# A change to a kernel

A Trainium2 kernel in raw Bass. Each change is traced through the code before it is run; then its result is given, and at the end why.

## The inputs

From the reference program:

~~~python
D_MODEL = 2048
BATCH = 1
SEQ = 256
DEPTH = 2
D_FOURIER = D_MODEL // 2
FOURIER_GROUPS = 8
FOURIER_GROUP_DIM = D_FOURIER // FOURIER_GROUPS
V_HEAD_DIM = 128
D_ATTN = D_MODEL // 2
N_HEADS = D_ATTN // V_HEAD_DIM
QK_NOPE_DIM = 128
QK_ROPE_DIM = 64
QK_HEAD_DIM = QK_NOPE_DIM + QK_ROPE_DIM
Q_LORA_RANK = D_MODEL // 4
KV_LORA_RANK = D_MODEL // 8
D_MIX = D_FOURIER + D_ATTN
IN_SPLITS = (D_FOURIER, D_FOURIER, Q_LORA_RANK, KV_LORA_RANK, QK_ROPE_DIM, D_ATTN)
D_IN = sum(IN_SPLITS)
ROPE_THETA = 10000.0
Q_BLOCK = 128
NORM_EPS = 1e-6
DEEPNORM_ALPHA = (2 * DEPTH) ** 0.25
DEEPNORM_BETA = (8 * DEPTH) ** -0.25
EPS = 1e-6
POOL_WINDOWS = (2, 4, 8, 16)
POOL_GROUPS = len(POOL_WINDOWS)
POOL_WIDTH = D_MODEL // 2
POOL_GC = POOL_WIDTH // POOL_GROUPS
DSA_HEADS = 16
DSA_HEAD_DIM = 64
DSA_WIDTH = DSA_HEADS * DSA_HEAD_DIM
IDX_HEADS = 16
IDX_DIM = 64
DSA_MAX_TOPK = 256
SWA_Q_HEADS = 32
SWA_KV_HEADS = 4
SWA_HEAD_DIM = 64
SWA_WIDTH = SWA_Q_HEADS * SWA_HEAD_DIM
def setup_inputs(seed=0):
    out = dict(first_inputs(seed))
    for name, value in second_inputs(seed + 1).items():
        if name != "x":
            out[name + "_2"] = value
    return out
def setup_inputs(seed=0):
    import zlib
    import numpy as np
    out = dict(_drawn_inputs(seed))
    spreads = {}
    factors = {'b_ada': 4.751,
     'q_norm': 8.0,
     'w_q_b': 3.031,
     'kv_norm': 8.0,
     'even_norm_2': 3.85,
     'even_pool_scale_2': 8.0,
     'even_q_gain_2': 8.0,
     'even_k_gain_2': 8.0,
     'odd_norm_2': 8.0,
     'odd_q_gain_2': 8.0,
     'odd_k_gain_2': 8.0,
     'odd_sinks_2': 34.63}
    for name, (base, spread) in spreads.items():
        noise = np.random.default_rng([zlib.crc32(name.encode()), seed]).standard_normal(out[name].shape)
        drawn = base * np.exp(spread * noise) if base else spread * noise
        out[name] = jnp.asarray(drawn.astype(out[name].dtype))
    for name, factor in factors.items():
        out[name] = (out[name] * factor).astype(out[name].dtype)
    return out
~~~

## The kernel

This version passes the check below. Parts that the changes do not touch are left out, as marked.

~~~python
import math
from collections import Counter
from contextlib import ExitStack
import numpy as np
import concourse.bass as bass
from concourse import mybir
F32 = mybir.dt.float32
F32R = mybir.dt.float32r
I32 = mybir.dt.int32
ALU = mybir.AluOpType
ACT = mybir.ActivationFunctionType
AX = mybir.AxisListType
D = 2048
# ... lines 14 to 27 left out
QT, QR, KN, VV, KR, UU, PP, PT, LAT, FM = 0, 2048, 3072, 5120, 7168, 7424, 9472, 10496, 11520, 13056
# ... lines 29 to 36 left out
class Free:
    def __init__(self, bufs):
        self.free = [(b, ()) for b in bufs]
    def get(self):
        return self.free.pop(0)
    def put(self, b, *signals):
        self.free.append((b, signals))
class Plan:
# ... lines 45 to 64 left out
        self.h_hi = [None] * KT
# ... lines 66 to 77 left out
    def tick(self, name, by=1):
        self.count[name] += by
        return (name, self.count[name])
    def step(self, kind, **s):
        self.order.append((kind, s))
        return s
# ... lines 84 to 90 left out
    def round(self):
        while self.queued and len(self.active) < WINDOW:
            self.active.append(self.queued.pop(0))
        for g in list(self.active):
            try:
                next(g)
            except StopIteration:
                self.active.remove(g)
    def drain(self, done=None):
# ... lines 100 to 109 left out
    def now(self, bufs):
        while not bufs.free:
            self.round()
        return bufs.get()
# ... lines 114 to 119 left out
    def prep(self, job):
        slot, free = self.stgs.get()
        while not self.starting and slot >= NSTG:
            self.retired.extend(free)
            slot, free = self.stgs.get()
        job["slot"] = slot
        ld = self.tick(f"landed{slot}", 16 * len(job["src"]))
        job["ld"] = ld
        self.step("load", slot=slot, src=job["src"], free=free)
        if job["mode"] == "split":
            hi, hfree = self.his.get()
            job["hi"] = hi
            a, b = self.tick("hi"), self.tick("lo")
            self.step("split", slot=slot, n=job["n"], hi=hi, ld=ld, hfree=hfree, hi_done=a)
            job["split"] = b
        elif job["mode"] == "ada":
            job["dve"](job)
# ... lines 137 to 149 stand in the diff
                self.prep(job)
                held.append(job)
            weights += fill
            if 2 <= i < n + 2 and self.jobs[i - 2]["mode"] == "pe":
# ... lines 154 to 170 stand in the diff
            src, at = [], 0
            for (w, c0, m) in cols:
                src.append((at, m, w, 2 * q, c0))
                at += m
# ... lines 175 to 183 stand in the diff
                self.stgs.put(job["slot"], tok)
# ... lines 185 to 197 stand in the diff
        for q in range(nq):
            def body(job, q=q):
                free = ()
                if q == 0:
                    g["pair"], free = self.pairs.get()
                tok = self.tick("mm")
                self.step("direct", q=q, nk=nk, pair=g["pair"], free=free, ld=job["ld"], split=job.get("split"), lat=Tk["lat"],
                          hi=job.get("hi"), slot=job["slot"], units=units, base=base)
                if split:
                    self.his.put(job["hi"], tok)
                self.stgs.put(job["slot"], tok)
                g["mm"] = tok
            def done():
                free = post(g["pair"], g["mm"])
                self.pair_put(g["pair"], *free)
            self.jobs.append(dict(mode="split" if split else "raw", src=src(q), n=sum(x[1] for x in src(q)), mm=body, pre=pre if q == 0 else None,
                                  post=done if q == nq - 1 else None))
    def ada(self, l, c0, n):
        st, out = {}, []
        per = 1024 // n
        for q in range(KT // per):
            def body(job, q=q):
                free = ()
                if q == 0:
                    st["a"], free = self.accs.get()
# ... lines 223 to 300 left out
    def ln(self, x, post=None):
# ... lines 302 to 315 left out
    def post_norm(self, l):
        tk = [self.tick("post_norm") for _ in range(4)]
# ... lines 318 to 329 left out
    def gate_post(self, l, blocks):
        def post(pair, mm):
            if blocks[-1] == KT - 1:
                self.y_split(range(2, 6), mm)
                return lambda: gate(pair, mm)
            free = gate(pair, mm)
            if blocks[0] == 8:
                self.y_early = [self.y_split((q,), (("sm_mm", self.count["sm_mm"]), ("pw_mm", self.count["pw_mm"]),
                                                    ("idx_mm", self.count["idx_mm"]), ("fw_mm", self.count["fw_mm"]),
                                                    ("fs_mm", self.count["fs_mm"])), l) for q in range(2)]
            return free
        def gate(pair, mm):
            free = []
            for j in range(2):
                b0 = blocks[2 * j]
                self.drain(lambda: self.z[b0] is not None and self.z[b0 + 1] is not None)
# ... lines 346 to 352 left out
        return post
    def y_split(self, qs, last, early=None):
        c = None
        for q in qs:
            hh, c = self.tick("h_hi"), self.tick("h_lo")
            self.step("y_split", q=q, y=[self.y[2 * q], self.y[2 * q + 1]], last=last if early is not None else (last,), hh=hh,
                      early=early)
            if early is None:
                self.h[2 * q] = self.h[2 * q + 1] = c
        return c
    def y_rest(self):
        self.drain()
        self.pbuf.free = [f for f in self.pbuf.free if f[0] != 3]
        self.later()
        c = self.y_split((6, 7), None)
        self.z_free = c
# ... lines 369 to 380 stand in the diff
                    self.step("out", tmp=i, tfree=ifree, gate=self.gate[g], prod=a, sum=x, **s)
                    self.gate_free[g] = a
                    self.tmps.put(i, x)
                    self.x[t, g] = st
                elif l == 2:
                    i, ifree = self.now(self.tmps)
                    sq = self.tick("sumsq")
                    self.step("out", tmp=i, tfree=ifree, done=a, **s)
                    self.tmps.put(i, sq)
                    self.x[t, g] = sq
                else:
                    self.step("out", done=a, **s)
                    self.x[t, g] = a
            return free
        return post
    def w_out(self, l, w):
        for g in range(4):
            def late(g=g):
                if g == 0:
                    self.y_rest()
                    if l < 2:
                        self.ln_in = self.tick("ln_landed", 32)
                        self.step("ln_load", l=l, scores=("score_mm", self.count["score_mm"]))
# ... lines 404 to 410 stand in the diff
        def begin():
            arf.extend(self.ar)
            Tk["fm"] = self.tick("fm_landed", 16)
            self.step("mla_begin", l=l, free=tuple(arf))
        def raw_post(first, n):
            def post(pair, mm):
                free = []
                if l == 0 and first == 0:
                    arf.extend(self.retired)
                    arf.extend(t for slot, toks in self.stgs.free for t in toks if slot >= NSTG)
                for b in range(n):
                    c, a = self.tick("raw"), self.tick("raw_sq")
                    self.step("raw_out", pair=pair, b=b, o=(first + b) * S, mm=mm, free=tuple(arf), raw=c)
                    Tk["sq", first + b], Tk["raw", first + b] = a, c
                    free += [c]
                if first == 4:
                    a = self.tick("kr_out")
                    self.step("kr_out", pair=pair, mm=mm, free=tuple(arf))
                    free.append(a)
                    self.start(rope(KR, a, "kr"))
                    self.start(latents())
                return free
            return post
# ... lines 434 to 474 left out
        def u_post(j):
            def post(pair, mm):
                a = self.tick("u_out")
                self.step("u_out", pair=pair, mm=mm, j=j, free=tuple(arf))
                Tk["u", j] = a
                for g in range(4 * j, 4 * j + 4):
                    self.start(fourier(g))
                return [a]
# ... lines 483 to 518 left out
        def q_post(g):
            def post(pair, mm):
                a, c = self.tick("q_out"), self.tick("qr_out")
                self.step("q_out", pair=pair, mm=mm, g=g, free=tuple(arf))
                Tk["q", 2 * g] = Tk["q", 2 * g + 1] = a
                self.start(rope(QR + g * S, c, ("qr", g)))
                return [a, c]
# ... lines 526 to 534 left out
        def kv_post(g):
            def post(pair, mm):
                a, c = self.tick("k_out"), self.tick("v_out")
                self.step("kv_out", pair=pair, mm=mm, g=g, free=tuple(arf), lat=Tk["lat"])
                Tk["k", 2 * g] = Tk["k", 2 * g + 1] = a
                Tk["v", g] = c
                self.start(heads(2 * g))
                if g == 3:
                    self.pbuf.put(3, mm)
                return [a, c]
# ... lines 545 to 598 left out
    def softmax_heads(self, kind, h, Tk, qtok, ktok, ttok, rq, mask, zb):
# ... lines 600 to 602 left out
        mm = self.tick("sm_mm")
        self.step("sm_mm", layer=kind, h=h, banks=[b0, b1], free=[f0, f1], q=qtok, k=ktok)
        yield
        L, nm, nmx, ss, es, ex, d = ([None, None] for _ in range(7))
# ... lines 607 to 638 left out
        mm = self.tick("sv_mm")
# ... lines 640 to 649 left out
        mm = None
# ... lines 651 to 673 left out
    def k_norm(self, parts, sq, raw, gq, gk, Tk, second=False):
# ... lines 675 to 703 left out
    def even(self):
# ... lines 705 to 712 left out
        def iq_post(j):
            def post(pair, mm):
                for m in range(2):
                    Tk["iq", 2 * j + m] = self.tick("iq_out")
                self.step("iq_out", pair=pair, mm=mm, dst=IQ + 4 * j * S, free=tuple(arf), sig="iq_out")
                return [Tk["iq", 2 * j + 1]]
# ... lines 719 to 738 left out
        def scores():
            last = None
            while ("k", 0) not in Tk or "iw" not in Tk:
                yield
            for h in range(0, 16, 2):
# ... lines 744 to 747 left out
                L, a = [None, None], [None, None]
# ... lines 749 to 754 left out
                for n in range(2):
# ... lines 756 to 758 left out
                    last = c
# ... lines 760 to 768 left out
        def q_post(j):
            def post(pair, mm):
                for m in range(2):
                    a = self.tick("q2_out")
                    Tk["q", 4 * j + 2 * m] = Tk["q", 4 * j + 2 * m + 1] = a
                self.step("iq_out", pair=pair, mm=mm, dst=Q2 + 4 * j * S, free=tuple(arf), sig="q2_out")
                return [a]
# ... lines 776 to 778 left out
        def p_post(j):
            def post(pair, mm):
                free = [x for f in self.accs.free for x in f[1]]
                a = self.tick("p_out")
                self.step("p_out", pair=pair, mm=mm, j=j, free=free)
                Tk["p", j] = a
                for g in (2 * j, 2 * j + 1):
                    self.start(pooling(g))
                return [a]
# ... lines 788 to 815 left out
    def odd(self):
# ... lines 817 to 833 left out
        def q_post(j):
            def post(pair, mm):
                for m in range(2):
                    a = self.tick("q3_out")
                    Tk["q", 4 * j + 2 * m] = Tk["q", 4 * j + 2 * m + 1] = a
                self.step("iq_out", pair=pair, mm=mm, dst=IQ + 4 * j * S, free=tuple(arf), sig="q3_out")
                self.start(self.head_rinv(4, IQ + 4 * j * S, {("q", k): Tk["q", 4 * j + k] for k in range(4)}, 80 + 16 * j, qr[j]))
                self.start(heads(j))
                return [a]
# ... lines 843 to 886 left out
    def whole(self):
# ... lines 888 to 890 left out
        first, rest = self.jobs[0:24], self.jobs[24:]
# ... lines 892 to 905 left out
        for q in range(4):
            held = [first[8 * g + 2 * q + i] for g in range(3) for i in range(2)]
# ... lines 908 to 933 left out
        for c0 in (2 * D, 2 * D + 1024):
            ex += self.ada(0, c0, 1024)
        for c0 in (0, 1024, D, D + 1024):
# ... lines 937 to 944 left out
        for c0 in (2 * D, 2 * D + 1024):
# ... lines 946 to 961 left out
def unit(kind, bk, off, c0, n=128, t=0):
    return dict(kind=kind, bk=bk, off=off, c0=c0, n=n, t=t)
A4 = [unit("A", j // 2, (j % 2) * S, j * 128) for j in range(4)]
B2 = [unit("B", t, 0, 0, 512, t) for t in range(2)]
UQ = [unit("A", 0, 0, 0), unit("A", 0, S, 128), unit("A", 1, 0, 256)]
UKV3 = [unit("A", 0, n * S, n * 128) for n in range(2)] + [unit("B", 1, t * S, 256, 256, t) for t in range(2)]
UKV = [unit("A", 0, 0, 0), unit("A", 0, S, 256), unit("B", 1, 0, 128, 256, 0), unit("B", 1, S, 128, 256, 1)]
class Queue:
    def __init__(self, eng):
        self.eng, self.passed = eng, {}
    def wait_ge(self, signal):
        if signal is None:
            return
        name, v = signal
        if self.passed.get(name, 0) < v:
            self.passed[name] = v
            self.eng.wait_ge(SEM[name], v)
    def wait_all(self, signals):
        for s in signals:
            self.wait_ge(s)
SEM = {}
def build(nc, A):
    with ExitStack() as ctx:
        def sb(name, shape, dt=F32):
            return ctx.enter_context(nc.sbuf_tensor(name, shape, dt))
        plan = Plan().whole()
        names = sorted(plan.count)
        names += ["x_landed", "c_landed", "const_landed", "brw_landed", "rows_landed", "pos_landed", "rel_landed",
                  "scr_landed", "out_landed", "c_mm", "c_tanh", "c_act", "ca", "cz", "set_mm", "rope_arg", "rope_tab",
                  "bias_mm", "ve", "ae"]
        SEM.clear()
        for n in names:
            SEM[n] = ctx.enter_context(nc.semaphore(n))
        with ExitStack() as same:
            stg = [same.enter_context(nc.sbuf_tensor(f"stg{i}", [128, 2, 512], F32)) for i in range(NSTG)]
            AR = same.enter_context(nc.sbuf_tensor("AR", [128, 14080], F32))
        wlo = [sb(f"wlo{i}", [128, 2, 512], F32R) for i in range(NSTG)]
        ARL = sb("ARL", [128, 14080], F32R)
        whi = [sb(f"whi{i}", [128, 2, 512], F32R) for i in range(NSPLIT)]
        X = sb("X", [128, 2, D])
# ... lines 1002 to 1005 left out
        ZL = sb("ZL", [128, KT, S], F32R)
# ... lines 1007 to 1036 left out
        PM = [ctx.enter_context(nc.psum_tensor(f"PM{i}", [128, 512], F32)) for i in range(4)]
# ... lines 1038 to 1042 left out
        weights = {f"w_ada{l}": A["w_ada"][l] for l in range(2)}
# ... lines 1044 to 1050 left out
        def sm(o, n):
            return SM[:, o:o + n]
# ... lines 1053 to 1083 left out
        def upper(h):
            return slice(64 * (h % 2), 64 * (h % 2) + 64)
        const, vec, rope_tab = ("const_landed", 160), ("vec", 1), ("rope_tab", 2)
        c_in = ("c_landed", 32)
        def sync(e):
            q = Queue(e)
            e.dma_start(ROWS[0:16, :], A["c"].rearrange("a (k p) -> (a k) p", p=128)).then_inc(SEM["c_landed"], 16)
            e.dma_start(IDN[:, :], cst[:, 0:128]).then_inc(SEM["c_landed"], 16)
            for t in range(2):
                e.dma_start(X[:, t, :], A["x"][0, t * 128:(t + 1) * 128, :]).then_inc(SEM["x_landed"], 16)
            for kind, s in plan.order:
                if kind == "load":
                    slot = s["slot"]
                    q.wait_all(s["free"])
                    for (at, n, w, k, c0) in s["src"]:
                        if n <= 512:
                            dst = stg[slot][:, :, at:at + n]
                            src = weights[w][k * 128:(k + 2) * 128, c0:c0 + n].rearrange("(k p) n -> p k n", p=128)
                        else:
# ... lines 1103 to 1108 stand in the diff
            q = Queue(e)
            e.dma_start(BRW[:, :], A["b_ada"].rearrange("l (b p) -> (l b) p", p=128)).then_inc(SEM["brw_landed"], 16)
            for dst, src in (
                    (ROT[:, :], cst[:, 128:256]), (TRI[:, :], cst[:, 256:384]), (SWP[:, :], cst[:, 4736:4864]),
                    (HLF[:, :], cst[:, 4864:5056]), (CSS[:, :, :], cst[:, 384:896].rearrange("p (t n) -> p t n", t=2)),
                    (CF[:, :, :], cst[:, 1408:1664].rearrange("p (t n) -> p t n", t=2)), (IB[:, :], cst[:, 1664:1667]),
                    (AR[0:32, 0:384], cst[0:32, 4224:4608]), (AR[0:32, 2560:2944], cst[0:32, 3203:3587]), (ONE[:, :], cst[:, 4608:4736])):
                e.dma_start(dst, src).then_inc(SEM["const_landed"], 16)
            for place, n, src in (("qn", 8, A["q_norm"]), ("kvn", 4, A["kv_norm"]), ("ps", 8, A["even_pool_scale_2"]),
                                  ("en", 16, A["even_norm_2"]), ("on", 16, A["odd_norm_2"])):
                at = PLACE[place]
                e.dma_start(ROWS[at:at + n, :], src.rearrange("l (b p) -> (l b) p", p=128)).then_inc(SEM["rows_landed"], 16)
            for name in ("even_q_gain_2", "even_k_gain_2", "odd_q_gain_2", "odd_k_gain_2"):
                at = PLACE[name]
                for h in range(2):
                    src = cst[0:1, 4608:4672] if name.startswith("even") and h == 0 else A[name]
                    e.dma_start(ROWS[at:at + 1, 64 * h:64 * h + 64], src).then_inc(SEM["rows_landed"], 16)
            e.dma_start(AR[0:1, 512:768].bitcast(I32), A["positions"]).then_inc(SEM["pos_landed"], 16)
            e.dma_start(AR[0:32, 384:416], A["rel_bias_2"]).then_inc(SEM["rel_landed"], 16)
            e.dma_start(SNK[:, :], bass.AP(A["odd_sinks_2"].tensor, 0, [[0, 128], [1, 32]])).then_inc(SEM["rel_landed"], 16)
# ... lines 1129 to 1131 left out
            for kind, s in plan.order:
                if kind == "setup":
                    q.wait_ge(("buckets", 1))
                    e.dma_start(scr[0:32, :], AR[0:32, 896:1280]).then_inc(SEM["scr_landed"], 16)
                    q.wait_ge(("buckets", 2))
                    e.dma_start(scr[32:64, :], AR[0:32, 2560:2944]).then_inc(SEM["scr_landed"], 16)
                elif kind == "mla_begin":
                    q.wait_all(s["free"])
                    e.dma_start(ar(FM, 1024).rearrange("p (g d) -> p g d", g=8),
                                A["w_fmix"][s["l"]].rearrange("g c d -> c g d")).then_inc(SEM["fm_landed"], 16)
                elif kind == "ln_load":
                    q.wait_ge(s["scores"])
                    for o, v in ((0, A["ln_g"]), (D, A["ln_b"])):
                        src = bass.AP(v.tensor, s["l"] * D, [[0, 128], [1, D]])
                        e.dma_start(ar(o, D), src).then_inc(SEM["ln_landed"], 16)
                elif kind == "even_begin":
# ... lines 1148 to 1150 left out
                    e.dma_start(GT[:, :].rearrange("p (g n) -> p g n", g=8),
                                A["even_pool_w_2"][0].rearrange("g (c p) d -> p (g c) d", p=128)).then_inc(SEM["pw_landed"], 16)
                    q.wait_ge(("scr_landed", 32))
                    toeplitz(ar(T0, 4096), 0, 16)
                elif kind == "toep_windowed":
                    q.wait_ge(s["pool"])
                    toeplitz(GT[:, :], 48, 8)
                    for n in range(4):
# ... lines 1159 to 1165 stand in the diff
        def tensor(e):
            q = Queue(e)
            q.wait_ge(c_in)
            e.transpose(PB[0][:, 0:16], ROWS[0:16, :], IDN[0:16, 0:16]).then_inc(SEM["c_mm"], 1)
            def mm(out, l, r, start, stop):
                return e.matmul(out, l, r, start=start, stop=stop, skip_group_check=True)
            for kind, s in plan.order:
                if "bank" in s and kind != "setup":
                    B = PB[s["bank"]]
                if kind == "mm":
                    q.wait_all(s["free"])
                    q.wait_ge(s["split"])
                    H, L = whi[s["hi"]], wlo[s["slot"]]
                    ins = None
                    for kk in range(2) if s["h_hi"] else ():
                        k = 2 * s["q"] + kk
                        q.wait_ge(s["h_hi"][kk])
                        opened = set()
                        for u in s["units"]:
                            b = PM[2 * s["pair"] + u["bk"]]
                            first = k == 0 and u["bk"] not in opened
                            opened.add(u["bk"])
                            for W in (H, L):
                                w = W[:, kk, u["c0"]:u["c0"] + u["n"]]
                                if u["kind"] == "A":
                                    mm(b[0:u["n"], u["off"]:u["off"] + S], w, Hh[:, k, :], first and W is H, False)
                                else:
                                    tk = slice(u["t"] * 128, u["t"] * 128 + 128)
                                    mm(b[:, u["off"]:u["off"] + u["n"]], Hh[:, k, tk], w, first and W is H, False)
                    for kk in range(2) if s["h_hi"] else ():
                        k = 2 * s["q"] + kk
                        q.wait_ge(s["h"][kk])
                        for u in s["units"]:
                            b = PM[2 * s["pair"] + u["bk"]]
                            w = H[:, kk, u["c0"]:u["c0"] + u["n"]]
                            if u["kind"] == "A":
                                ins = mm(b[0:u["n"], u["off"]:u["off"] + S], w, Hl[:, k, :], False, k == KT - 1)
                            else:
# ... lines 1204 to 1210 stand in the diff
                        for u in s["units"]:
                            b = PM[2 * s["pair"] + u["bk"]]
                            first = k == 0 and u["bk"] not in opened
                            opened.add(u["bk"])
                            wh, wl = (W[:, kk, u["c0"]:u["c0"] + u["n"]] for W in (H, L))
                            if u["kind"] == "A":
                                out = b[0:u["n"], u["off"]:u["off"] + S]
                                mm(out, wh, xh[:, kk, :], first, False)
                                mm(out, wh, xl[:, kk, :], False, False)
                                ins = mm(out, wl, xh[:, kk, :], False, k == KT - 1)
                            else:
                                out = b[:, u["off"]:u["off"] + u["n"]]
                                tk = slice(u["t"] * 128, u["t"] * 128 + 128)
                                mm(out, xh[:, kk, tk], wh, first, False)
                                mm(out, xh[:, kk, tk], wl, False, False)
                                ins = mm(out, xl[:, kk, tk], wh, False, k == KT - 1)
                    ins.then_inc(SEM["mm"], 1)
                elif kind == "direct" and s["split"] is None:
# ... lines 1229 to 1231 left out
                    W = stg[s["slot"]]
                    ins = None
                    for kk in range(2):
                        k = 2 * s["q"] + kk
                        opened = set()
                        for u in s["units"]:
                            b = PM[2 * s["pair"] + u["bk"]]
                            first = k == 0 and u["bk"] not in opened
# ... lines 1240 to 1249 left out
                elif kind == "direct":
                    q.wait_all(s["free"])
                    q.wait_ge(s["split"])
                    q.wait_ge(s["lat"])
                    H, L = whi[s["hi"]], wlo[s["slot"]]
                    ins = None
                    for kk in range(2):
                        k = 2 * s["q"] + kk
                        opened = set()
                        for u in s["units"]:
                            b = PM[2 * s["pair"] + u["bk"]]
                            first = k == 0 and u["bk"] not in opened
                            opened.add(u["bk"])
                            at = s["base"] + k
                            xh, xl = ARL[:, LAT + at * S:LAT + (at + 1) * S], ZL[:, 10 + at, :]
                            wh, wl = (W[:, kk, u["c0"]:u["c0"] + 128] for W in (H, L))
                            out = b[:, u["off"]:u["off"] + 256]
                            last = k == s["nk"] - 1
# ... lines 1268 to 1271 left out
                            else:
                                wh, wl = (bass.AP(a.tensor, a.offset, [list(a.ap[0]), [256, 2], [1, 128]]) for a in (wh, wl))
                                xh, xl = (x[:, u["t"] * 128:u["t"] * 128 + 128] for x in (xh, xl))
# ... lines 1275 to 1278 left out
                elif kind == "adap":
                    q.wait_all(s["free"])
                    q.wait_ge(("cz", 1))
# ... lines 1282 to 1324 left out
                elif kind == "setup":
# ... lines 1326 to 1328 left out
                    e.transpose(b1[:, 0:NV], ROWS[0:NV, :], IDN[0:NV, 0:NV]).then_inc(SEM["set_mm"], 1)
# ... lines 1330 to 1332 left out
                    e.matmul(b2[0:32, 0:384], AR[0:32, 384:416], AR[0:32, 0:384], start=True, stop=True).then_inc(SEM["set_mm"], 1)
                    q.wait_all(s["free"][2])
                    q.wait_ge(("rope_arg", 1))
                    e.matmul(b3[:, 0:S], ONE[0:1, :], AR[0:1, 1280:1536], start=True, stop=True).then_inc(SEM["set_mm"], 1)
# ... lines 1337 to 1351 left out
                elif kind == "lat_sum":
# ... lines 1353 to 1355 left out
                    for (first, nb, col) in ((0, 4, 0), (4, 2, 2)):
                        for t in range(2):
                            for k in range(nb):
                                q.wait_ge(s["sq"][first + k])
# ... lines 1360 to 1441 left out
                elif kind == "smt_mm":
                    q.wait_ge(s["d"])
                    q.wait_all(s["free"])
                    L = rbuf(s["buf"])
# ... lines 1446 to 1510 left out
        def scalar(e):
            q = Queue(e)
            q.wait_ge(("c_mm", 1))
            e.activation(CA[:, :], PB[0][:, 0:16], ACT.Tanh, scale=0.5).then_inc(SEM["c_tanh"], 1)
            def act(out, x, f=ACT.Copy, **k):
                return e.activation(out, x, f, **k)
            for kind, s in plan.order:
# ... lines 1518 to 1526 left out
                elif kind == "adap_out":
                    q.wait_ge(s["mm"])
                    q.wait_all(s["free"])
                    act(acc_of(dict(a=s["a"], n=512), 0), B[:, :]).then_inc(SEM["adap_out"], 1)
# ... lines 1531 to 1535 left out
                elif kind == "setup":
                    for n, T in enumerate((SIN, COS)):
                        q.wait_ge(("rope_arg", 2 + n))
                        act(T[:, :], T[:, :], ACT.Sin).then_inc(SEM["rope_tab"], 1)
                elif kind == "trans":
# ... lines 1541 to 1554 left out
                    if s["q"] == 0:
# ... lines 1556 to 1566 left out
                        ins.then_inc(SEM["h_hi"], 1)
                    else:
                        q.wait_ge(s["aff"])
                        q.wait_ge(s["h_free"])
                        act(Hh[:, 2 * s["q"]:2 * s["q"] + 2, :], two(TMP[s["tmp"]][:, :])).then_inc(SEM["h_hi"], 1)
                elif kind == "xn":
                    cols = slice(512 * s["c"], 512 * s["c"] + 512)
                    q.wait_ge(s["ready"])
# ... lines 1575 to 1580 left out
                elif kind == "post_norm" and s["l"] == 0:
                    q.wait_ge(s["z_free"])
                    q.wait_ge(s["out"][1])
                    act(XN[:, 0, :], X[:, 0, :], accum_out=sm(s["sum"], 1)).then_inc(SEM["pn_sum"], 1)
                    q.wait_ge(s["summed"])
                    act(sm(s["nm"], 1), sm(s["sum"], 1), scale=-1.0 / D).then_inc(SEM["pn_mean"], 1)
                    q.wait_ge(s["mean"])
                    act(XN[:, 0, :], X[:, 0, :], ACT.Square, bias=sm(s["nm"], 1), accum_out=sm(s["sq"], 1)).then_inc(SEM["pn_sq"], 1)
                elif kind == "post_norm":
                    q.wait_ge(s["z_free"])
                    for n in range(4):
                        t, cols = n // 2, slice(1024 * (n % 2), 1024 * (n % 2) + 1024)
                        q.wait_ge(s["out"][n])
                        act(XN[:, t, cols], X[:, t, cols], ACT.Square, accum_out=sm(s["ss"] + n, 1)).then_inc(SEM["sumsq"], 1)
# ... lines 1595 to 1598 left out
                elif kind == "y_split":
                    sl = slice(2 * s["q"], 2 * s["q"] + 2)
                    q.wait_all(s["y"])
                    q.wait_all(s["last"])
                    act(y_place(s, 0), Z[:, sl, :]).then_inc(SEM["h_hi"], 1)
                elif kind == "out" and s["l"] == 2:
                    t, g = s["t"], s["g"]
                    q.wait_ge(s["done"])
# ... lines 1607 to 1609 left out
                elif kind == "raw_out":
                    q.wait_ge(s["raw"])
# ... lines 1612 to 1666 left out
                elif kind == "sm_exp":
                    q.wait_ge(s["nmx"])
                    L = rbuf(s["buf"])
# ... lines 1670 to 1725 left out
        def vector(e):
            q = Queue(e)
            own = [0]
            def seen(ins):
                own[0] += 1
                ins.then_inc(SEM["ve"], 1)
                return ("ve", own[0])
            def stt(out, in0, scalar, in1, op0, op1):
                return e.scalar_tensor_tensor(out=out, in0=in0, scalar=scalar, in1=in1, op0=op0, op1=op1)
            def rsqrt(v, y, t, ready, last="ve"):
                q.wait_ge(ready)
                a = seen(e.tensor_scalar(y.bitcast(I32), v.bitcast(I32), -0.5, 1597463007.0, ALU.mult, ALU.add))
                for i in range(3):
                    q.wait_ge(a)
                    a = seen(e.tensor_tensor(t, y, y, ALU.mult))
                    q.wait_ge(a)
                    a = seen(stt(t, t, -0.5, v, ALU.mult, ALU.mult))
                    q.wait_ge(a)
                    ins = stt(y, t, 1.5, y, ALU.add, ALU.mult)
                    if i == 2 and last != "ve":
                        ins.then_inc(SEM[last], 1)
# ... lines 1747 to 1752 stand in the diff
            q.wait_ge(a)
            e.tensor_scalar(CA[:, :], CA[:, :], 0.5, None, ALU.mult).then_inc(SEM["ca"], 1)
            q.wait_ge(z)
            q.wait_ge(("ca", 1))
            e.tensor_copy(CZ[:, :, 0], CA[:, :]).then_inc(SEM["cz"], 1)
            def setup(s):
                b1, b2, b3 = (PB[b] for b in s["bank"])
                q.wait_ge(("set_mm", 1))
                e.tensor_copy(VEC[:, 0:NV], b1[:, 0:NV]).then_inc(SEM["vec"], 1)
                q.wait_ge(("pos_landed", 16))
                e.tensor_copy(AR[0:1, 1280:1536], AR[0:1, 512:768].bitcast(I32)).then_inc(SEM["rope_arg"], 1)
                q.wait_ge(("set_mm", 2))
                e.tensor_copy(AR[0:32, 896:1280], b2[0:32, 0:384]).then_inc(SEM["buckets"], 1)
                e.tensor_tensor(AR[0:32, 2560:2944], AR[0:32, 2560:2944], b2[0:32, 0:384], ALU.add).then_inc(SEM["buckets"], 1)
                q.wait_ge(("set_mm", 3))
# ... lines 1768 to 1772 left out
                for n, (dst, shift) in enumerate(((SIN, 0.0), (COS, 0.25))):
# ... lines 1774 to 1778 left out
                    a = seen(stt(ar(2304, S), ar(2048, S), -C1, ar(1536, S), ALU.mult, ALU.add))
                    for c in (C2, C3):
                        q.wait_ge(a)
                        a = seen(stt(ar(2304, S), ar(2048, S), -c, ar(2304, S), ALU.mult, ALU.add))
# ... lines 1783 to 1785 left out
                    e.tensor_scalar(dst[:, :], dst[:, :], -3.1415925, None, ALU.max).then_inc(SEM["rope_arg"], 1)
            def meanvar(s, last, ready):
                mv, v = sm(s["mv"], 4), sm(s["v"], 2)
                q.wait_ge(ready)
                for t in range(2):
# ... lines 1791 to 1797 stand in the diff
                if "pair" in s:
                    P0, P1 = PM[2 * s["pair"]], PM[2 * s["pair"] + 1]
                if kind == "split":
                    n = s["n"]
                    q.wait_ge(s["hi_done"])
                    q.wait_ge(s["ld"])
                    e.tensor_tensor(wlo[s["slot"]][:, :, 0:n], stg[s["slot"]][:, :, 0:n], whi[s["hi"]][:, :, 0:n].bitcast(F32),
                                    ALU.subtract).then_inc(SEM["lo"], 1)
                elif kind == "ada":
                    q.wait_ge(s["ld"])
                    q.wait_ge(("ca", 1))
                    q.wait_all(s["free"])
                    for i in range(s["per"]):
# ... lines 1811 to 1813 left out
                        else:
                            q.wait_ge(s["prev"][i])
                            ins = stt(acc_of(s, i), staged(s, i), CA[:, k:k + 1], acc_of(s, i), ALU.mult, ALU.add)
# ... lines 1817 to 1842 left out
                elif kind == "trans":
                    T = TMP[s["tmp"]]
                    if s["q"] % 2 == 0:
# ... lines 1846 to 1850 left out
                        for kk in range(2):
                            k = 2 * s["q"] + kk
                            out, pin = T[:, kk * S:(kk + 1) * S], B[:, kk * S:(kk + 1) * S]
# ... lines 1854 to 1860 left out
                    sl = slice(2 * s["q"], 2 * s["q"] + 2)
# ... lines 1862 to 1865 left out
                elif kind == "ln":
                    mv, v, y = sm(s["mv"], 4), sm(s["v"], 2), sm(s["y"], 2)
                    q.wait_ge(s["x"])
                    for t in (1,) if s["post"] else (0, 1):
                        for g in range(4):
                            a = seen(e.bn_stats(STA[:, t, g, :], X[:, t, g * 512:(g + 1) * 512]))
                    if s["post"]:
                        p = s["post"]
                        q.wait_ge(a)
                        a = seen(e.bn_aggr(mv[:, 2:4], STA[:, 1, :, :]))
                        q.wait_ge(p["squared"])
# ... lines 1877 to 1883 stand in the diff
                    stt(sm(s["nb"], 1), mv[:, 2:3], -1.0, y[:, 1:2], ALU.mult, ALU.mult).then_inc(SEM["nb"], 1)
                elif kind == "rms":
                    v, y = sm(s["v"], 2), sm(s["y"], 2)
                    ss = SS2[:, :] if s["ss"] is None else sm(s["ss"], s["nss"])
                    q.wait_ge(s["sst"])
# ... lines 1889 to 1895 stand in the diff
                    q.wait_ge(s["ready"])
                    q.wait_ge(s["z_free"])
                    if s["how"] == "rms":
                        ins = e.tensor_scalar(out, x, y, None, ALU.mult)
                    elif s["nm"] is None:
                        ins = e.tensor_scalar(out, x, sm(s["mv"], 1), y, ALU.subtract, ALU.mult)
                    else:
                        ins = e.tensor_scalar(out, x, sm(s["nm"], 1), y, ALU.add, ALU.mult)
                    ins.then_inc(SEM["xn0"], 1)
                elif kind == "post_norm":
                    a = meanvar(s, "ve", s["x"])
                    mv, y = sm(s["mv"], 4), sm(s["y"], 2)
                    q.wait_ge(s["ln"])
                    for t in range(2):
                        q.wait_ge(a)
                        b = seen(stt(X[:, t, :], X[:, t, :], mv[:, 2 * t:2 * t + 1], ar(0, D), ALU.subtract, ALU.mult))
                        q.wait_ge(b)
                        for o in (0, 1024):
                            x = X[:, t, o:o + 1024]
                            stt(x, x, y[:, t:t + 1], ar(D + o, 1024), ALU.mult, ALU.add).then_inc(SEM["post_norm"], 1)
                elif kind == "gate":
# ... lines 1917 to 1919 left out
                    stt(T[:, :], T[:, :], 1.0, pb[:, :], ALU.add, ALU.mult).then_inc(SEM["gate_in"], 1)
                    q.wait_ge(s["pr"])
                    q.wait_all(s["z"])
                    stt(zz, T[:, :], 0.5, zz, ALU.mult, ALU.mult).then_inc(SEM["gate_y"], 1)
                elif kind == "y_split":
                    sl = slice(2 * s["q"], 2 * s["q"] + 2)
                    q.wait_ge(s["hh"])
                    q.wait_all(s["last"])
                    q.wait_all(s["y"])
                    e.tensor_tensor(y_place(s, 1), Z[:, sl, :], y_place(s, 0).bitcast(F32), ALU.subtract).then_inc(SEM["h_lo"], 1)
                elif kind == "out":
# ... lines 1931 to 1933 left out
                    if s["l"] < 2:
# ... lines 1935 to 1940 left out
                        stt(x, x, ALPHA, T[:, :], ALU.mult, ALU.add).then_inc(SEM["out_x"], 1)
# ... lines 1942 to 1945 left out
                elif kind == "raw_out":
# ... lines 1947 to 1949 left out
                    e.tensor_copy(ar(RAW + s["o"], S), (P0, P1)[b // 2][:, (b % 2) * S:(b % 2 + 1) * S]).then_inc(SEM["raw"], 1)
                elif kind == "rope":
                    T, dst = TMP[s["tmp"]], ar(s["dst"], S)
                    q.wait_ge(s["mm"])
                    q.wait_ge(rope_tab)
# ... lines 1955 to 1974 left out
                elif kind == "lat":
                    q.wait_ge(s["mm"])
                    q.wait_ge(vec)
                    for k in range(6):
                        g = PLACE["qn"] + 4 * s["l"] + k if k < 4 else PLACE["kvn"] + 2 * s["l"] + k - 4
                        o = 0 if k < 4 else S
                        q.wait_ge(s["raw"][k])
                        stt(ar((RAW if s["l"] else LAT) + k * S, S), ar(RAW + k * S, S), VEC[:, g:g + 1], B[:, o:o + S], ALU.mult, ALU.mult).then_inc(
# ... lines 1983 to 2008 left out
                elif kind == "score_max":
# ... lines 2010 to 2012 left out
                    e.tensor_scalar(sm(s["nm"], 2), sm(s["m"], 2), -SC, None, ALU.mult).then_inc(SEM["score_max"], 1)
# ... lines 2014 to 2021 left out
                elif kind == "sm_max":
                    h, layer, L = s["h"], s["layer"], rbuf(s["buf"])
# ... lines 2024 to 2049 left out
                elif kind == "sm_prob":
                    L, ss = rbuf(s["buf"]), sm(s["ss"], 2)
# ... lines 2052 to 2067 left out
                elif kind == "rinv":
                    n, v = s["n"], s["v"]
                    q.wait_ge(s["ry"])
                    e.tensor_scalar(RIW[:, v:v + n], sm(s["y"], n), 0.125, None, ALU.mult).then_inc(SEM["rinv"], 1)
# ... lines 2072 to 2085 left out
                elif kind == "kn":
                    k, g1, g2 = ar(s["ko"], S), s["g1"], s["g2"]
                    q.wait_ge(s["mm"])
                    q.wait_ge(s["raw"])
# ... lines 2090 to 2103 left out
                elif kind == "idx_acc":
                    h, L, acc = s["h"], rbuf(s["buf"]), ar(SCO, 384)
                    q.wait_ge(s["a"])
                    q.wait_ge(s["iw"])
                    q.wait_ge(s["last"])
# ... lines 2109 to 2116 left out
                elif kind == "top_tri":
                    q.wait_ge(s["last"])
# ... lines 2119 to 2224 left out
~~~

## The check

Each version is built for the chip and then run in the instruction-level simulator with its race detector on. The run must end, and the outputs must be finite and agree with the reference within bounds. A version can fail by a data race, a semaphore race, a deadlock, NaN or inf, wrong values, a read of memory that it has not written, or a refusal by the build. The simulator fills memory that was never written with NaN and refuses most reads of bytes that still belong to an earlier tile.

## Change 1, to the kernel above

~~~diff
--- before.py
+++ after.py
@@ -137,13 +137,29 @@
     def run(self):
         n = len(self.jobs)
         held, weights = [], 0
+        def done(j):
+            if j.get("pre"):
+                j["pre"]()
+            if j.get("mm") and j["mode"] != "pe":
+                j["mm"](j)
+            if j.get("post"):
+                j["post"]()
+            if j["mode"] in ("split", "raw"):
+                self.round()
+                self.round()
         for i in range(n + AHEAD):
             job = self.jobs[i] if i < n else dict(mode=None)
             fill = job["mode"] in ("split", "raw", None)
             if weights == AHEAD and fill:
                 j = next(x for x in held if x["mode"] in ("split", "raw"))
+                if j.get("final"):
+                    while held[0] is not j:
+                        done(held.pop(0))
+                    done(held.pop(0))
+                    weights -= 1
+                    j = next((x for x in held if x["mode"] in ("split", "raw")), {})
                 if j.get("first"):
-                    j["first"]()
+                    j.pop("first")()
             if i < n:
                 if job.get("last_chunk"):
                     self.starting = False
@@ -154,17 +170,10 @@
                 self.jobs[i - 2]["mm"](self.jobs[i - 2])
             while weights > AHEAD or self.starting and len(held) > AHEAD:
                 j = held.pop(0)
-                if j.get("pre"):
-                    j["pre"]()
-                if j.get("mm") and j["mode"] != "pe":
-                    j["mm"](j)
-                if j.get("post"):
-                    j["post"]()
+                done(j)
                 if j["mode"] in ("split", "raw"):
                     weights -= 1
-                    self.round()
-                    self.round()
-    def group(self, cols, units, post, pre=None, late=None, early=None):
+    def group(self, cols, units, post, pre=None, late=None, early=None, final=False):
         g = {}
         n = sum(c[2] for c in cols)
         for q in range(8):
@@ -175,9 +184,11 @@
             def body(job, q=q):
                 if q == 0:
                     g["pair"], g["free"] = self.pairs.get()
+                if final and q == 7:
+                    g["mm0"] = self.tick("mm_t0")
                 tok = self.tick("mm")
                 here = early is not None and q < 2
-                self.step("mm", q=q, early=early if here else None, pair=g["pair"], free=g["free"] if q == 0 else (), split=job["split"],
+                self.step("mm", q=q, mm0=g.get("mm0"), early=early if here else None, pair=g["pair"], free=g["free"] if q == 0 else (), split=job["split"],
                           hi=job["hi"], slot=job["slot"], units=units, h=[self.y_early[q]] * 2 if here else [self.h[2 * q], self.h[2 * q + 1]],
                           h_hi=[self.h_hi[2 * q], self.h_hi[2 * q + 1]] if job.get("fresh") else None)
                 self.his.put(job["hi"], tok)
@@ -185,13 +196,13 @@
                 g["mm"] = tok
                 self.mm_last = tok
             def done():
-                free = post(g["pair"], g["mm"])
+                free = post(g["pair"], g["mm"], g["mm0"]) if final else post(g["pair"], g["mm"])
                 if callable(free):
                     self.later = lambda: self.pair_put(g["pair"], *free())
                 else:
                     self.pair_put(g["pair"], *free)
             self.jobs.append(dict(mode="split", src=src, n=n, mm=body, pre=pre if q == 0 else late if q == 3 else None,
-                                  post=done if q == 7 else None))
+                                  post=done if q == 7 else None, final=final and q == 7))
     def direct(self, split, nk, src, units, base, post, Tk, pre=None):
         g = {}
         nq = nk // 2
@@ -369,12 +380,12 @@
         for k in range(KT):
             self.z[k] = None
     def out_post(self, l, g):
-        def post(pair, mm):
+        def post(pair, mm, mm0=None):
             free = []
             for t in range(2):
                 a = self.tick("out_in")
                 free.append(a)
-                s = dict(l=l, g=g, t=t, pair=pair, mm=mm)
+                s = dict(l=l, g=g, t=t, pair=pair, mm=mm0 if mm0 and t == 0 else mm)
                 if l < 2:
                     i, ifree = self.now(self.tmps)
                     x, st = self.tick("out_x"), self.tick("out_stat")
@@ -404,7 +415,7 @@
                     if l == 2:
                         self.toep = self.tick("toep_landed", 96)
                         self.step("toep_windowed", logits=("sm_logit", self.count["sm_logit"]), pool=self.pool_mm)
-            self.group([(w, g * 512, 512)], B2, self.out_post(l, g), late=late, early=l)
+            self.group([(w, g * 512, 512)], B2, self.out_post(l, g), late=late, early=l, final=g == 3)
     def mla(self, l):
         w = f"w_in{l}"
         Tk, arf = {}, []
@@ -1103,6 +1114,10 @@
                             dst = stg[slot][:, :, :].rearrange("p k n -> p (k n)")
                             src = weights[w][k * 128:(k + 1) * 128, c0:c0 + n]
                         e.dma_start(dst, src).then_inc(SEM[f"landed{slot}"], 16)
+                elif kind == "out" and s["l"] == 3 and s["g"] == 3:
+                    t = s["t"]
+                    q.wait_ge(s["done"])
+                    e.dma_start(A["out"][0, t * 128:(t + 1) * 128, 1536:2048], X[:, t, 1536:2048]).then_inc(SEM["out_landed"], 16)
             q.wait_ge(("out_landed", 128))
             q.wait_ge(("scr_landed", 32))
         def gpsimd(e):
@@ -1159,7 +1174,7 @@
                         toeplitz(AC[:, n * 512:(n + 1) * 512], 56 + 2 * n, 2)
                     q.wait_ge(s["logits"])
                     toeplitz(ar(T0, 4096), 32, 16)
-                elif kind == "out" and s["l"] == 3:
+                elif kind == "out" and s["l"] == 3 and s["g"] < 3:
                     t, cs = s["t"], slice(s["g"] * 512, (s["g"] + 1) * 512)
                     q.wait_ge(s["done"])
                     e.dma_start(A["out"][0, t * 128:(t + 1) * 128, cs], X[:, t, cs]).then_inc(SEM["out_landed"], 16)
@@ -1204,7 +1219,20 @@
                                 tk = slice(u["t"] * 128, u["t"] * 128 + 128)
                                 ins = mm(b[:, u["off"]:u["off"] + u["n"]], Hl[:, k, tk], w, False, k == KT - 1)
                     xh, xl = y_place(s, 0), y_place(s, 1)
-                    for kk in () if s["h_hi"] else range(2):
+                    if s["mm0"]:
+                        q.wait_ge(s["h"][0])
+                        q.wait_ge(s["h"][1])
+                        for u in s["units"]:
+                            out = PM[2 * s["pair"] + u["bk"]][:, u["off"]:u["off"] + u["n"]]
+                            tk = slice(u["t"] * 128, u["t"] * 128 + 128)
+                            for kk in range(2):
+                                wh, wl = (W[:, kk, u["c0"]:u["c0"] + u["n"]] for W in (H, L))
+                                mm(out, xh[:, kk, tk], wh, False, False)
+                                mm(out, xh[:, kk, tk], wl, False, False)
+                                ins = mm(out, xl[:, kk, tk], wh, False, kk == 1)
+                            if u["t"] == 0:
+                                ins.then_inc(SEM["mm_t0"], 1)
+                    for kk in () if s["h_hi"] or s["mm0"] else range(2):
                         k = 2 * s["q"] + kk
                         q.wait_ge(s["h"][kk])
                         opened = set()
@@ -1747,6 +1775,26 @@
                         return None
                     a = seen(ins)
                 return a
+            def rsqrt2(v, y, t, ready, last="ve"):
+                q.wait_ge(ready)
+                seen(e.tensor_scalar(y.bitcast(I32), v.bitcast(I32), -0.5, 1597463007.0, ALU.mult, ALU.add))
+                a = seen(e.tensor_scalar(v, v, -0.5, None, ALU.mult))
+                a, b = [a, a], [None, None]
+                for i in range(3):
+                    for c in range(2):
+                        q.wait_ge(a[c])
+                        yc = y[:, c:c + 1]
+                        b[c] = seen(stt(t[:, c:c + 1], yc, v[:, c:c + 1], yc, ALU.mult, ALU.mult))
+                    for c in range(2):
+                        q.wait_ge(b[c])
+                        yc = y[:, c:c + 1]
+                        ins = stt(yc, t[:, c:c + 1], 1.5, yc, ALU.add, ALU.mult)
+                        if i == 2 and last != "ve":
+                            if c == 1:
+                                ins.then_inc(SEM[last], 1)
+                        else:
+                            a[c] = seen(ins)
+                return a[1] if last == "ve" else None
             z = seen(e.memset(CZ[:, :, :], 0.0))
             q.wait_ge(("c_tanh", 1))
             a = seen(stt(CA[:, :], CA[:, :], 1.0, PB[0][:, 0:16], ALU.add, ALU.mult))
@@ -1791,7 +1839,7 @@
                     a = seen(e.bn_aggr(mv[:, 2 * t:2 * t + 2], STA[:, t, :, :]))
                 q.wait_ge(a)
                 a = seen(e.tensor_scalar(v, mv[:, 1::2], EPS, None, ALU.add))
-                return rsqrt(v, sm(s["y"], 2), sm(s["t"], 2), a, last)
+                return rsqrt2(v, sm(s["y"], 2), sm(s["t"], 2), a, last)
             for kind, s in plan.order:
                 if "bank" in s and kind != "setup":
                     B = PB[s["bank"]]
@@ -1877,7 +1925,7 @@
                         seen(e.tensor_scalar(v[:, 0:1], sm(p["sq"], 1), 1.0 / D, EPS, ALU.mult, ALU.add))
                         q.wait_ge(a)
                         a = seen(e.tensor_scalar(v[:, 1:2], mv[:, 3:4], EPS, None, ALU.add))
-                        a = rsqrt(v, y, sm(s["t"], 2), a)
+                        a = rsqrt2(v, y, sm(s["t"], 2), a)
                     else:
                         a = meanvar(s, "ve", a)
                     q.wait_ge(a)
@@ -1889,7 +1937,7 @@
                     a = seen(e.tensor_reduce(v, two(ss), AX.X, ALU.add))
                     q.wait_ge(a)
                     a = seen(e.tensor_scalar(v, v, 1.0 / D, EPS, ALU.mult, ALU.add))
-                    rsqrt(v, y, sm(s["t"], 2), a, "rms_y")
+                    rsqrt2(v, y, sm(s["t"], 2), a, "rms_y")
                 elif kind == "xn":
                     cols = slice(512 * s["c"], 512 * s["c"] + 512)
                     out, x, y = XN[:, 0, cols], X[:, 0, cols], sm(s["y"], 1)
~~~

### Trace

1. The hunks, in the diff's order.
 - `run`: pop/post code moves into `done(j)`. A job marked `final` is finished before the next `prep`, and `first` is popped when called.
 - `group`: takes `final`, ticks `mm_t0` at q 7, passes `mm0` to the step and to `post`.
 - `out_post`: t 0 waits on `mm0`, t 1 on `mm`.
 - `w_out`: group g 3 is final.
 - sync/gpsimd: the two stores of l 3, g 3 move to the sync queue, on `out_landed`.
 - tensor: for `mm0`, q 7 runs unit by unit instead of kk by kk.
 - vector: `rsqrt2` replaces `rsqrt` in `meanvar`, `ln` and `rms`; it touches v, y, t in SM and semaphores `ve`, `rms_y`.

2. `run`, middle trip. In steady state a trip starts with weights = AHEAD, prep adds one, and the while loop pops one. With a final job as first held weight, the new lines finish everything before it and it, giving AHEAD-1. `prep` then gives AHEAD, and `while weights > AHEAD` does nothing. The trip again ends at AHEAD, so later trips keep their rhythm. `held[0] is not j` stops at j, which is in the list.

3. Is `first` called twice or lost? After the final, j becomes the next weight and its `first` runs by `pop`. On the next fill trip the same job heads the list; its key is gone, so no second call. The call still comes after the final's `post`, which has set `self.x`, and after its two rounds. This closes.

4. The tail. The last trips have mode None, and each adds a phantom weight. On trip n+AHEAD-1 one real weight is left, q 7 of l 3, g 3, marked final. It is done, `next(..., {})` returns an empty dict, `{}.get("first")` is None, weights return to AHEAD, and the held list is empty of weights. No job is dropped.

5. Could finishing early build a cycle? `done` emits the `mm` and `out` steps before the next `load` and `split`. All engines walk `plan.order`, and every token in the moved steps was ticked earlier: `job["split"]` by the final's own prep, `h` by `y_split`. A load that now follows only waits on values ticked earlier. No wait points forward.

6. `mm0` naming. `g` is per group; `g["mm0"]` is set only at `final and q == 7`, so q 0 to 6 carry None. `tick` puts `mm_t0` into `plan.count`, and `names = sorted(plan.count)` creates its semaphore. One tick per final group meets one `ins.then_inc(SEM["mm_t0"], 1)`, since only B2's first unit has t 0. Closed by those lines.

7. Tensor q 7: k is 14 and 15, so in the old code `first` was always False, as the new constant False. For t 0, bank 0 of the pair, the six products are hh, hl, lh for kk 0 and 1; the old loop made the same products interleaved with t 1. `w` columns `u["c0"]`.. are 0:512. Both `h` values are waited for first. After the loop `ins` is t 1's last matmul, and the shared `ins.then_inc(SEM["mm"], 1)` fires once; the old loop over kk runs zero trips. The sum is the same.

8. Does Vector reading t 0 collide with PE? PE goes on writing `PM[2*pair+1]` while the t 0 step reads after `mm_t0`. B2 gives t 0 bank 0 and t 1 bank 1, separate banks. The Trainium skill's PSUM page says different banks run clean, and that matmuls complete in program order, so the increment on t 0's last matmul covers that bank's group. The exact PSUM read of `out` is in left-out lines. Freeing of the pair rests on both `out_in` values, and t 1's value needs `mm`. The half-finished pair is not released early.

9. Stores. `out_landed` still gets 8 × 16 = 128: six DMAs on gpsimd (g 0 to 2), two on sync. `q.wait_ge(("out_landed", 128))` needs every one, so no subset of increments meets it. Each sync store waits `s["done"]`, the `out_in` value of its own t, which the l 3 branch passes as `done=a`. Columns 1536:2048 equal g 3's. Sync has no earlier store of that region.

10. `rsqrt2`, first trip. y = guess from v, then v *= -0.5, signals N and N+1. Is the read of v by the guess ordered against the in-place write? No wait lies between them, only the order of one Vector queue, which the Trainium skill's PSUM page describes as strict FIFO; the hazard documented on its VectorE page is stale read after write, and that page does not cover a later write over an earlier read of the same two columns, so this stays a risk. `q.wait_ge(a)` at N+1 counts both increments, so y and v are complete before t is formed.

11. Loop of `rsqrt2`. i 0: t0 = y0·v·y0 with v now -0.5v, t1 likewise; wait b0, y0 = (t0+1.5)·y0; wait b1, y1. At i 1 `a[0]` and `a[1]` guard each column, so t's overwrite follows its reader. The formula is y(1.5 - 0.5vy²), equal to the old one up to rounding. The old v is not needed afterwards in the printed callers: `post_norm`, `ln` and `xn` read mv and y.

12. The last trip with `rms_y`: y0's final write has no signal and only y1's increments. Can a reader on `rms_y` see y0 unfinished? y1's write is the next instruction on the same in-order engine, and an engine-attached increment fires at its completion, after y0's. With `last == "ve"` both are signalled and `a[1]` counts both. One `rms_y` increment per step, as in the old code.

13. Weighing. Operands are [128,1] SBUF columns as scalars, legal for Vector. The scheduling, counts and banks close. The riskiest accesses are the unsignalled y0 write and the in-place v write; both rest on Vector's in-order queue, with `ins.then_inc(SEM[last], 1)` on the later column and `q.wait_ge(a[c])` at the loop's head. The forecast is a pass, with a data race as the leftover risk.

Verdict before the run: it passes the check (chance of passing: 77 in 100).

### Result

The version failed with a semaphore race.

~~~text
SemaphoreRace: SP (I-1354) increments semaphore 239:out_landed from 96 to 112 and is not ordered after Pool (I-18313)'s wait for it >= 96, which can be met by Pool (I-1417) (incremented it to 16), Pool (I-1419) (incremented it to 32), Pool (I-1421) (incremented it to 48), Pool (I-1423) (incremented it to 64), Pool (I-1425) (incremented it to 80), Pool (I-1427) (incremented it to 96) and also by Pool (I-1419) (incremented it to 32), Pool (I-1421) (incremented it to 48), Pool (I-1423) (incremented it to 64), Pool (I-1425) (incremented it to 80), Pool (I-1427) (incremented it to 96) and this update: on hardware the wait may pass after either.
~~~

## Trying a fix

The message sets a Pool wait for out_landed >= 96 (I-18313) against an SP increment from 96 to 112 (I-1354). Six Pool stores, l 3 and g 0 to 2 with two t each, raise it by 6 * 16 = 96. The change moved g 3's stores to sync on the same semaphore. No printed Pool line waits for 96; the wait likely belongs to the kernel's end and covers Pool's own DMAs. SP's store waits only for s["done"], so its 16 could stand in for an unfinished Pool store, such as the one from I-1417. SP's increments have to come after the six that Pool counts. A wait for 96 before SP's stores supplies this, keeps them on sync, leaves the final 128 intact and needs no further semaphore.

~~~diff
--- before.py
+++ after.py
@@ -1116,4 +1116,5 @@
                         e.dma_start(dst, src).then_inc(SEM[f"landed{slot}"], 16)
                 elif kind == "out" and s["l"] == 3 and s["g"] == 3:
+                    q.wait_ge(("out_landed", 96))
                     t = s["t"]
                     q.wait_ge(s["done"])
~~~

Only Pool's six stores can bring out_landed to 96 before SP issues its own two, and both SP increments then follow those six. The final wait for 128 still counts all eight. No cycle is visible: Pool's stores belong to earlier groups, and no load should follow the last group. The leftover risk is a second fault, such as the unsignalled y0 write in rsqrt2 or another end-of-kernel wait. Chance of passing: 87 in 100.

The patched version stopped with an error in the simulator.

~~~text
RuntimeError: Attempt to update semaphore #239 out_landed but it's being used by a software dma
~~~

### A second try, on top of the first

The first cause was right, but its patch fell short: the race message is gone, and a second fault in the same sharing shows. The new message says that semaphore #239, out_landed, is being used by a software DMA when another update is attempted. Pool's six stores for g 0 to 2 are software DMAs and bring it to 6 * 16 = 96. The change's two stores for g 3 come from sync, a hardware queue, and raise the same semaphore. Ordering them does not alter who owns it, so they need one that only sync's DMAs raise. c_landed has two such increments, 32 in all, at the start, and likely only early readers. The two stores take it to 64; out_landed ends at 96. Sync's last waits must ask for both.

~~~diff
--- before.py
+++ after.py
@@ -1116,9 +1116,9 @@
                         e.dma_start(dst, src).then_inc(SEM[f"landed{slot}"], 16)
                 elif kind == "out" and s["l"] == 3 and s["g"] == 3:
-                    q.wait_ge(("out_landed", 96))
                     t = s["t"]
                     q.wait_ge(s["done"])
-                    e.dma_start(A["out"][0, t * 128:(t + 1) * 128, 1536:2048], X[:, t, 1536:2048]).then_inc(SEM["out_landed"], 16)
-            q.wait_ge(("out_landed", 128))
+                    e.dma_start(A["out"][0, t * 128:(t + 1) * 128, 1536:2048], X[:, t, 1536:2048]).then_inc(SEM["c_landed"], 16)
+            q.wait_ge(("out_landed", 96))
+            q.wait_ge(("c_landed", 64))
             q.wait_ge(("scr_landed", 32))
         def gpsimd(e):
~~~

Each semaphore now has DMAs of one queue only. Tensor's wait for c_landed >= 32 precedes the whole chain to the last out_in values, so the late increments are ordered after it. The waits for 96 and 64 cover all eight stores, and no semaphore is added. The leftover risk is an unprinted reader of c_landed, or a fault in rsqrt2 or in the outputs that the stopped run hid. Chance of passing: 88 in 100.

The patched version passed the check.

The run confirms that the build and check accept the two stores on `c_landed`; the patched version was not run on a chip. The patch cures the fault and keeps both stores on sync. It adds no order between the two queues' stores, but `c_landed` now serves two purposes. That its unprinted readers come early is a guess. In the first try, "needs no further semaphore" is false for `out_landed`: the simulator refused the sharing even with the wait.

## Why change 1 failed

The rule from the first message is that one wait must not be meetable by different sets of increments, unless the extra increment is ordered after the wait or after those it counted. The simulator's error adds a second: a semaphore in use by a software DMA takes no update from a hardware queue, here not even behind a wait for all six software increments. The error names no updater; that it was SP's store is borne out by the patch that moved only that increment and passed. In the first kernel all eight stores were on Pool, which kept both rules.

The Trainium skill's DMA page warns that DMAs in flight sharing a semaphore can fill each other's count, so the early pass is real on a chip. Harm is not settled: in the failing version SP's last wait still covered every store, and neither Pool's wait nor what follows it is in a printed line.

The trace in hindsight. Step 9 fell short at "so no subset of increments meets it". That holds for SP's wait at 128, the full total. The step assumed it was the only wait and did not ask what mixing queues does to one counter. Step 13 carried this on with "The scheduling, counts and banks close" and named only Vector's writes as a risk, so its forecast of a pass was wrong.

The diff itself showed the mixing: `s["g"] < 3` stays on Pool, while SP raises the same name. The other printed DMA semaphores, such as `x_landed`, `const_landed` and `scr_landed`, are each raised from one queue. That habit also kept software and hardware DMAs apart.

Steps 10 and 12 rest on the order of Vector's queue. The patched version keeps both places and the check accepts them.

To carry over. When a change moves some DMAs to another issuing queue, check whether their completion semaphore is still raised by the old queue. A wait for the full total does not make the shared counter safe for a wait on one queue's share, and between a software and a hardware queue an added wait does not make the sharing legal: give the moved DMAs a semaphore that their own queue raises.
